# A change to a kernel

A Trainium2 kernel in raw Bass. Each change is traced through the code before it is run; then its result is given, and at the end why.

## The inputs

From the reference program:

~~~python
D_MODEL = 1024
BATCH = 1
SEQ = 512
DEPTH = 1
CHUNK = 64
N_META = 16
Q_BLOCK = 128
HEAD_DIM = 64
N_HEADS_FOX = 8
N_HEADS_SB = 8
WIDTH_FOX = N_HEADS_FOX * HEAD_DIM
WIDTH_SB = N_HEADS_SB * HEAD_DIM
D_FF = 2816
CONV_WIDTH = 3
EPS = 1e-6
SPLIT_SIZES = (WIDTH_FOX, WIDTH_FOX, WIDTH_FOX, N_HEADS_FOX,
               WIDTH_SB, WIDTH_SB, WIDTH_SB, D_MODEL, D_MODEL)
PROJ_WIDTH = sum(SPLIT_SIZES)
SPLIT_POINTS = tuple(sum(SPLIT_SIZES[:i + 1]) for i in range(len(SPLIT_SIZES) - 1))
GRID_W = 64
ATTN_HEADS = 8
ATTN_KV_HEADS = 2
ATTN_HEAD_DIM = 64
ATTN_WIDTH = ATTN_HEADS * ATTN_HEAD_DIM
KV_WIDTH = ATTN_KV_HEADS * ATTN_HEAD_DIM
ROPE_THETA = 10000.0
MLSTM_HEADS = 4
MLSTM_HEAD_DIM = 128
MLSTM_WIDTH = MLSTM_HEADS * MLSTM_HEAD_DIM
MLSTM_CHUNK = 64
CONV_WIDTH_2 = 5
N_GATES = 4 * MLSTM_HEADS
FORGET_BIAS_LO = 3.0
FORGET_BIAS_HI = 6.0
MIX_WIDTH = ATTN_WIDTH + MLSTM_WIDTH
IN_PROJ_WIDTH = ATTN_WIDTH + 2 * KV_WIDTH + 4 * MLSTM_WIDTH + N_GATES
def setup_inputs(seed=0):
    out = dict(first_inputs(seed))
    for name, value in second_inputs(seed + 1).items():
        if name != "x":
            out[name + "_2"] = value
    return out
def setup_inputs(seed=0):
    import zlib
    import numpy as np
    out = dict(_drawn_inputs(seed))
    spreads = {}
    factors = {'conv_b': 3.401,
     'b_ada_2': 2.848,
     'norm_mix_g_2': 8.0,
     'q_norm_g_2': 8.0,
     'k_norm_g_2': 8.0,
     'conv_b_2': 200.0,
     'mlstm_norm_g_2': 32.52,
     'norm_ffn_g_2': 6.052,
     'final_norm_g_2': 22.935}
    for name, (base, spread) in spreads.items():
        noise = np.random.default_rng([zlib.crc32(name.encode()), seed]).standard_normal(out[name].shape)
        drawn = base * np.exp(spread * noise) if base else spread * noise
        out[name] = jnp.asarray(drawn.astype(out[name].dtype))
    for name, factor in factors.items():
        out[name] = (out[name] * factor).astype(out[name].dtype)
    return out
~~~

## The kernel

This version passes the check below. Parts that the changes do not touch are left out, as marked.

~~~python
from contextlib import ExitStack
import numpy as np
import concourse.bass as bass
from concourse import mybir
F = mybir.dt.float32
R = mybir.dt.float32r
ALU = mybir.AluOpType
ACT = mybir.ActivationFunctionType
AX = mybir.AxisListType
P = 128
T1 = 528
Q0 = 12
TQ = T1 - Q0
T2 = 512
CH = 2048
# ... lines 16 to 37 left out
def _chunk(name, width):
    W_AT[name] = (sum(w for _, w in W_CHUNKS), width)
# ... lines 40 to 42 left out
for _n, _c in (("qa", 2), ("ka", 2), ("va", 2), ("qb", 2), ("kb", 2), ("vb", 2), ("ga", 4), ("gb", 4)):
    for _i in range(_c):
        _chunk((_n, _i), 2048)
for _i in range(4):
    _chunk(("woa", _i), 1024)
    _chunk(("wob", _i), 1024)
for _i in range(4):
    _chunk(("wout", _i), 2048)
for _i in range(22):
    _chunk(("up", _i), 2048)
for _i in range(22):
    _chunk(("down", _i), 1024)
for _i in range(96):
    _chunk(("ada", _i), 512)
for _n, _c in (("q2", 1), ("kq", 1), ("qk2", 4), ("o2", 2)):
    for _i in range(_c):
        _chunk((_n, _i), 2048)
for _n in ("wo2a", "wo2b"):
    for _i in range(4):
        _chunk((_n, _i), 1024)
_chunk(("q3", 0), 1024)
for _i in range(4):
    _chunk(("v5", _i), 1288)
_chunk(("gt2", 0), 1024)
for _i in range(22):
    _chunk(("gu2", _i), 2048)
for _i in range(22):
    _chunk(("down2", _i), 1024)
# ... lines 71 to 75 left out
ORDER += [("wout", _i) for _i in range(4)] + [("up", _i) for _i in range(22)] + [("down", _i) for _i in range(22)]
ORDER += [("q2", 0), ("kq", 0), ("q3", 0), ("v5", 0), ("v5", 1), ("gt2", 0), ("o2", 0), ("o2", 1)]
ORDER += [("qk2", _i) for _i in range(4)] + [("v5", 2), ("v5", 3)] + [("wo2a", _i) for _i in range(4)]
ORDER += [("wo2b", _i) for _i in range(4)] + [("gu2", _i) for _i in range(22)] + [("down2", _i) for _i in range(22)]
AT = {c: n for n, c in enumerate(ORDER)}
# ... lines 81 to 87 left out
for _s, _n, _l in (("mm_qk", 2, [("qa", 0), ("qa", 1), ("ka", 0), ("ka", 1), ("qb", 0), ("qb", 1), ("kb", 0), ("kb", 1)]),
                   ("mm_v", 5, [("va", 0), ("va", 1), ("vb", 0), ("vb", 1)]),
                   ("mm_gate", 2, [("ga", _i) for _i in range(4)] + [("gb", _i) for _i in range(4)]),
                   ("mm_y", 2, [("woa", _i) for _i in range(4)] + [("wob", _i) for _i in range(4)]), ("mm_wout", 2, [("wout", _i) for _i in range(4)]),
                   ("mm_up", 2, [("up", _i) for _i in range(22)]), ("mm_v5", 4, [("v5", _i) for _i in range(2)]),
                   ("mm_cv", 2, [("qk2", _i) for _i in range(4)]), ("mm_o2", 2, [("o2", _i) for _i in range(2)]),
                   ("mm_w2a", 2, [("wo2a", _i) for _i in range(4)]), ("mm_w2b", 2, [("wo2b", _i) for _i in range(4)]),
                   ("mm_gu", 2, [("gu2", _i) for _i in range(22)])):
    for _i, _c in enumerate(_l):
        USED[_c] = (_s, _n * (_i + 1))
# ... lines 98 to 110 left out
for _i in range(2):
    _n = AT["down2", _i]
# ... lines 113 to 122 left out
for _d, _n in enumerate(("down", "down2")):
    for _i in range(22):
        USED[_n, _i] = ("mm_dn", dn_count(_d, _i // 11, _i % 11, 3 if _i % 11 == 10 else 1))
# ... lines 126 to 131 left out
FILL_A += [("vb", _i, _t) for _i in range(2) for _t in range(5)]
# ... lines 133 to 136 left out
ADA_UP = [[48 + _i] for _i in range(22)]
# ... lines 138 to 144 left out
SEMS = (
# ... lines 146 to 151 left out
    "a_acc", "a_mv", "mod",
    "mm_gate", "ev_gate", "mm_y", "ev_y", "g_sum", "m_hi", "m_lo",
    "mm_wout", "ev_wo_a", "ev_wo_d", "rs_a", "rs_b",
    "mm_up", "up_c", "up_u", "up_gl", "up_a", "mm_dn", "an_hi", "an_lo", "ev_dn_a", "ev_dn_d", "ev_d2",
# ... lines 156 to 170 left out
def build(nc, W, XT, VECS, CONS, ROPE, OUT):
    with ExitStack() as ctx:
        S = {n: ctx.enter_context(nc.semaphore(n)) for n in SEMS + DMA_SEMS}
        count = [0]
        def sb(st, shape, dt=F, side=None):
            count[0] += 1
            return st.enter_context(nc.sbuf_tensor(f"t{count[0]}", shape, dt, side=side))
        ps = ctx.enter_context(nc.psum_tensor("ps", [P, 8, 512], F))
        psf = ps[:, :, :].rearrange("p b n -> p (b n)")
        wraw = sb(ctx, [P, NRAW, CH])
        whi = sb(ctx, [P, 2, CH], R)
        wlo = sb(ctx, [P, 2, CH], R)
        con = sb(ctx, [P, NCON])
        vec = sb(ctx, [P, NVEC])
        idr = sb(ctx, [P, P], R)
        mr_s = sb(ctx, [P, P], R)
        mr_tos = sb(ctx, [P, P], R)
        mr_s32 = sb(ctx, [P, 32], R)
        mr_l32 = sb(ctx, [P, 32], R)
        selr = sb(ctx, [P, 8], R)
# ... lines 191 to 195 left out
        gm2 = sb(ctx, [P, 8])
        condc = vec[:, VEC["c2"]:VEC["c2"] + 8]
        rst = sb(ctx, [P, T1])
        sq = [sb(ctx, [P, T1]) for _ in range(2)]
        tmp = [sb(ctx, [P, T1]) for _ in range(2)]
        b1 = ExitStack()
        xnh = sb(b1, [P, 8, T1], R)
        xnl = sb(b1, [P, 8, T1], R)
        oa = sb(b1, [P, 8, T1], R)
        oah, oal = oa[:, 0:4, :], oa[:, 4:8, :]
        s_x, s_fox, s_b, s_foxw = ExitStack(), ExitStack(), ExitStack(), ExitStack()
        xuh, xul = sb(s_x, [P, 8, T1], R, side="right"), oa
        s_x.close()
        qkb = sb(s_b, [P, 8, T1], side="right")
        vb = sb(s_b, [P, 5, 512], side="right")
        qka = sb(s_fox, [P, 8, T1])
        va = sb(s_fox, [P, 5, 512])
        ct = sb(s_fox, [P, T1], R)
        sel4 = sb(s_fox, [P, 256], R)
        fxb = [sb(s_foxw, [P, 2, T2]) for _ in range(2)]
        fxt = [sb(s_foxw, [P, 2, T2]) for _ in range(2)]
        fxmn, fxrs, fxri = (sb(s_foxw, [P, 36]) for _ in range(3))
        s_foxw.close()
        s_fox.close()
        s_sb, s_m1 = ExitStack(), ExitStack()
        ma = sb(b1, [P, 8, TQ])
        gt = [sb(b1, [P, TQ]) for _ in range(4)]
        obh, obl = oah, oal
        kp = [sb(s_sb, [P, 2, T2]) for _ in range(2)]
        kq = [sb(s_sb, [P, 2, T2]) for _ in range(2)]
        kt = sb(s_sb, [P, 2, T2])
        raw1 = [sb(s_sb, [P, 512]) for _ in range(3)]
        acc = [rst[:, 0:512], sq[0][:, 0:512], None, None]
        s_sb.close()
        s_b.close()
        mh = sb(s_m1, [P, 8, TQ], R, side="right")
        ml = sb(s_m1, [P, 8, TQ], R, side="right")
        s_m1.close()
        b1.close()
        s_f, s_u = ExitStack(), ExitStack()
        x2h = sb(s_f, [P, 8, TQ], R)
        x2l = sb(s_f, [P, 8, TQ], R)
        mo = sb(s_f, [P, 8, TQ])
        aF = sb(s_f, [P, 22, T2])
        raw2 = [sb(s_f, [P, 512]) for _ in range(3)]
        acc[2:4] = [sb(s_f, [P, 512])[:, :] for _ in range(2)]
        uc = [sb(s_u, [P, TQ]) for _ in range(2)]
# ... lines 243 to 250 stand in the diff
        hnh = sb(s_h, [P, 8, T2], R)
        hnl = sb(s_h, [P, 8, T2], R)
        s_h.close()
        yh = sb(b2, [P, 4, T2], R)
        yl = sb(b2, [P, 4, T2], R)
        S1 = sb(b2, [P, 4, T2])
        pm = [sb(b2, [P, T2]) for _ in range(2)] + [rst[:, 0:T2]]
        mb2 = sb(b2, [P, T2])
        dg = [sb(b2, [P, P]) for _ in range(2)]
        dcol = [sb(b2, [P, 8]) for _ in range(2)]
        scol = sb(b2, [P, 8])
        sb(b2, [P, 232])
        qkm = sb(b2, [P, 8, T2])
        v2 = sb(b2, [P, 4, 644])
        mrow = [sb(b2, [P, T2], R) for _ in range(2)]
        gcol, ncol = vec[:, 0:32], vec[:, VEC["bada"]:VEC["bada"] + 32]
        sig = sb(b2, [P, 4, T2])
        rowt = [sb(s_row, [4, T2]) for _ in range(6)]
        s_row.close()
        S_ = [sb(b2, [P, 4, T2]), S1]
        mb = [sb(b2, [P, T2]) for _ in range(2)] + [mb2]
        yah = sb(b2, [P, 4, T2], R, side="right")
        yal = sb(b2, [P, 4, T2], R, side="right")
        rope = sb(b2, [P, 4, T2])
        qk2 = sb(b2, [P, 6, T2])
        gqb = [rope[:, 2 * i:2 * i + 2, :] for i in range(2)]
        gqt = [sb(b2, [P, 2, T2]) for _ in range(2)]
        cols = vec[:, VEC["cw"]:VEC["cw"] + 176]
        gqmx, gqmn, gqrs, gqri = (cols[:, 32 * i:32 * i + 32] for i in range(4))
        rcq = cols[:, 128:168]
        cv = [rst[:, 0:T2 + 4], tmp[1][:, 0:T2 + 4]]
        r_sq = [sq[0][:, 0:T2], sq[1][:, 0:T2], rst[:, 0:T2]]
        r_rs = [tmp[i][:, 0:T2] for i in range(2)]
        hm = [sq[i][:, 0:T2] for i in range(2)]
        rb = [tmp[i][:, 0:T2] for i in range(2)]
        b2.close()
        b3 = ExitStack()
        s_g, s_z = ExitStack(), ExitStack()
        sb(s_g, [P, 3, T2])
        b12h, b12l = (sb(s_g, [P, 4, 256], R) for _ in range(2))
        s_g.close()
        aG = sb(b3, [P, 22, T2])
        b11h, b11l, t1h, t1l = (sb(s_z, [P, 4, 256], R) for _ in range(4))
        s_z.close()
        dh2, dl2 = [None] * 4, [None] * 4
        for v in (0, 2):
            dh2[v:v + 2] = [sb(b3, [P, T2], R) for _ in range(2)]
            dl2[v:v + 2] = [sb(b3, [P, T2], R) for _ in range(2)]
        b2xh, b2xl = (sb(b3, [P, 4, T2], R) for _ in range(2))
        t2h, t2l, t3h, t3l, t4h, t4l = (sb(b3, [P, 4, 256], R) for _ in range(6))
# ... lines 301 to 316 left out
        def bank(b, n, rows=slice(0, P), off=0):
# ... lines 318 to 344 left out
        def _(sp_):
# ... lines 346 to 375 left out
            for n in range(AT["ga", 0] + 10, AT["up", 0] + 2):
                weights(n)
            for i in range(22):
                weights(AT["up", i] + 2)
# ... lines 380 to 392 left out
        def _(po):
# ... lines 394 to 416 left out
        def _(pe):
# ... lines 418 to 457 left out
            def col_stat(src, n, b, first, rhs):
                for j, (a, _) in enumerate(col_tiles(n)):
                    ins = pe.matmul(bank(b, 1, off=j), src[:, a:a + 128], rhs, start=(first and j == 0), stop=True,
# ... lines 461 to 525 left out
            def fox_scores(n):
# ... lines 527 to 543 left out
                else:
                    p, t = divmod(n - 2, 4)
                    L = 128 * t + 128
# ... lines 547 to 626 left out
            def sb_scores(n):
# ... lines 628 to 646 left out
                else:
                    p, t = divmod(n - 2, 4)
                    L = 128 * t + 128
# ... lines 650 to 729 left out
            for n in range(20):
                fill_b(n)
                if n >= 2:
                    sb_values(n - 2)
                if 1 <= n <= 18:
                    sb_turn(n - 1, 0)
                if n + 1 < 18:
                    sb_scores(n + 1)
                if 1 <= n <= 18:
                    sb_turn(n - 1, 1)
            for f in range(20, 32):
                fill_b(f)
            for c in range(4):
                w = weights(AT["wout", c], 8)
                for i in range(2):
                    j = 2 * c + i
                    if j == 0:
                        pe.wait_ge(S["ev_gate"], 12)
                        pe.wait_ge(S["mod"], 1)
                    elif j == 1:
                        pe.wait_ge(S[evac_b(29)[0]], evac_b(29)[1])
                    else:
                        pe.wait_ge(S["ev_wo_a"] if j % 2 else S["ev_wo_d"], j // 2)
                    tile(w, i, 128, 8, mh, ml, 0, HQ, 2 * (j % 2), ("m_lo", 0) if j == 0 else None
                         ).then_inc(S["mm_wout"], 1)
            pe.wait_ge(S["ev_y"], 16)
            norm_sums(1, 4)
            norm_spread(1, 4)
            for c in range(22):
                w = weights(AT["up", c], 8)
                if c == 0:
                    pe.wait_ge(S["ev_wo_a"], 4)
                    pe.wait_ge(S["ev_wo_d"], 4)
                    for k in range(8):
                        pe.wait_ge(S["xl"], 17 + k)
                        for z, b in enumerate((0, 2)):
                            for q in range(2):
                                cols, a = slice(128 * z, 128 * z + 128), q * HQ[0]
                                ins = three(bank(b + q, HQ[q]), w[0][:, k, cols], w[1][:, k, cols],
                                            x2h[:, k, a:a + HQ[q]], x2l[:, k, a:a + HQ[q]], k == 0, k == 7)
                            if k == 7:
                                ins.then_inc(S["mm_up"], 1)
                        norm_sum_of(2, 6, k)
                    norm_spread(2, 6)
                    continue
                for i in range(2):
                    j = 2 * c + i
                    if j == 3:
# ... lines 778 to 783 stand in the diff
            def down(d, name, ah, al, free, beside=lambda g, c: None):
                for g in range(2):
                    for c in range(11):
                        u = 22 * g + 2 * c
                        n = AT[name, 11 * g + c]
                        pe.wait_ge(S["w_lo"], split_count(n))
                        parts = [(kk, m) for kk in range(2) for m in range(4)]
                        if c == 10:
                            parts = [(kk, m) for m in range(4) for kk in range(2)]
                        for z, (kk, m) in enumerate(parts):
                            k, i, b = 2 * c + kk, (u + kk) % 4, 4 * g + m
                            if (m == 0 and c < 10) or z < 2:
                                pe.wait_ge(S["an_lo"], 44 * d + u + kk + 1)
                            if c == 0 and kk == 0:
                                free(b)
                            o = W_OFF.get(n, 0) + 512 * kk + 128 * m
                            cols = slice(o, o + 128)
                            ins = three(bank(b, T2), whi[:, n % 2, cols], wlo[:, n % 2, cols], ah[i][:, :], al[i][:, :],
                                        k == 0, k == 21)
                            if (c < 10 and m == 3) or k == 21:
# ... lines 804 to 813 stand in the diff
                if g == 0 and c in (2, 9):
                    ada_sums(8 if c == 2 else 9, 7, 0 if c == 2 else 4)
                if g == 1 and c in (4, 9):
                    if c == 4:
                        pe.wait_ge(S["ev_dn_d"], 1)
                    ada_sums(10 if c == 4 else 11, 0, 0 if c == 4 else 4)
            down(0, "down", dh1, dl1, free_up, ada_beside)
            pe.wait_ge(S["ev_dn_d"], 1)
            pe.wait_ge(S["ev_dn_a"], 1)
            pe.wait_ge(S["mod"], 5)
            norm_sums(3, 0)
            norm_spread(3, 0)
            pe.wait_ge(S["ev_dn_d"], 2)
            pe.wait_ge(S["ev_dn_a"], 2)
            for k in range(8):
                norm_sum_of(4, 2, k)
            norm_spread(4, 2)
            w, w2 = weights(AT["q2", 0], 8), weights(AT["kq", 0], 8)
            pe.wait_ge(S["rst"], 4)
            for k in range(8):
                pe.wait_ge(S["xl"], 25 + k)
                for b, (x, c) in enumerate(((w2, 0), (w, 0), (w, 128))):
                    ins = three(bank(b, T2), x[0][:, k, c:c + 128], x[1][:, k, c:c + 128], hnh[:, k, :], hnl[:, k, :],
                                k == 0, k == 7)
                    if k == 7:
                        ins.then_inc(S["mm_q2"], 1)
            def rope_norm(n):
                pe.wait_ge(S["r_sq"], n + 1)
                if n >= 1:
                    pe.wait_ge(S["r_eps"], n)
                for t in range(4):
                    ins = pe.matmul(bank(6, 2, off=8 * n + 2 * t), r_sq[n % 3][:, 128 * t:128 * t + 128], C("hsel"),
                                    start=(t == 0), stop=True, skip_group_check=True)
                ins.then_inc(S["r_col"], 1)
            def rope_turn(n):
                pe.wait_ge(S["ev_q2"], n + 1)
                if n >= 1:
                    pe.wait_ge(S["r_y"], 3 * n - 2)
                pe.matmul(bank(7, T2), C("perm"), qk2[:, QT[n], :], start=True, stop=True).then_inc(S["r_pm"], 1)
            def v5_first(kh, ts):
                w = weights(AT["v5", kh], 4)
                for t in ts:
                    if kh == 0:
                        pe.wait_ge(S["ev_q2"], t + 1)
                    out, a = bank(t, 322), slice(128 * t, 128 * t + 128)
                    for k in range(4):
                        pe.matmul(out, hnh[:, 4 * kh + k, a], w[0][:, k, :], start=(kh == 0 and k == 0), stop=False)
                        pe.matmul(out, hnh[:, 4 * kh + k, a], w[1][:, k, :], start=False, stop=False)
# ... lines 862 to 1169 left out
        def _(ac):
            def split(n):
                if n >= len(ORDER):
                    return
                width = W_AT[ORDER[n]][1]
                if n >= 2:
                    ac.wait_ge(S[USED[ORDER[n - 2]][0]], USED[ORDER[n - 2]][1])
                ac.wait_ge(S[f"d_w{n % 2}"], 16 * (n // 2 + 1))
                o = W_OFF.get(n, 0)
                ac.activation(whi[:, n % 2, o:o + width], wraw[:, n % 2, 0:width], ACT.Copy).then_inc(S["w_hi"], 1)
            def square(i, k, src):
                n = NORM_N[i]
                if NORM_BY_PE[i]:
                    if k >= 2:
                        ac.wait_ge(S["col"], COL0[i] + k - 1)
                    ac.activation(sq[k % 2][:, 0:n], src, ACT.Square).then_inc(S["sq"], 1)
                elif k == 0:
                    ac.activation(rst[:, 0:n], src, ACT.Square).then_inc(S["sq"], 1)
                else:
                    if k >= 3:
                        ac.wait_ge(S["sum"], SUM0[i] + k - 2)
                    ac.activation(sq[k % 2][:, 0:n], src, ACT.Square).then_inc(S["sq"], 1)
# ... lines 1192 to 1265 left out
            def fox_exp(n):
# ... lines 1267 to 1273 left out
                else:
                    L = 128 * ((n - 2) % 4) + 128
# ... lines 1276 to 1279 left out
            def fox_turned(n):
                L = 512 if n < 2 else 128 * ((n - 2) % 4) + 128
# ... lines 1282 to 1318 left out
            def sb_sigmoids(n):
                if n < 2:
                    src, dst = bank(2 + 2 * n, T1), [b[n][:, :, :].rearrange("p a n -> p (a n)")[:, 0:T1] for b in (kp, kq)]
                else:
                    L = 128 * ((n - 2) % 4) + 128
                    src, dst = pair(2 + 2 * (n % 2), L), [b[n % 2][:, :, 0:L] for b in (kp, kq)]
# ... lines 1325 to 1329 left out
                ac.activation(dst[1], src, ACT.Sigmoid, scale=-1.0).then_inc(S["k_sg"], 1)
                ac.activation(dst[0], src, ACT.Sigmoid).then_inc(S["k_sg"], 1)
            def sb_turned(n):
                L = 512 if n < 2 else 128 * ((n - 2) % 4) + 128
# ... lines 1334 to 1347 left out
                ac.wait_ge(S["k_o"], p + 3)
                ac.activation(obh[:, p, :], qkb[:, p, :], ACT.Copy).then_inc(S["k_hi"], 1)
            def fill_b(f):
                kind, n = FILL_B[f]
                if kind == "gate":
                    if n >= 4:
                        ac.wait_ge(S["ev_y"] if n < 12 else S["g_sum"], n - 3 if n < 12 else n - 11)
                    ac.wait_ge(S["mm_gate"], n + 1)
                    ac.activation(halves(gt[n % 4][:, :]), pair(0 if f < 20 else (2, 4, 6)[(f - 20) % 3], TQ // 2),
                                  ACT.Sigmoid).then_inc(S["ev_gate"], 1)
                elif n >= 8:
                    ac.wait_ge(S["g_sum"], n - 7)
                    ac.activation(mh[:, n - 8, :], ma[:, n - 8, :], ACT.Copy).then_inc(S["m_hi"], 1)
            for n in range(20):
                if n % 2 == 0:
                    split(AT["ga", 0] + n // 2 + 1)
                if n < 18:
                    sb_sigmoids(n)
                fill_b(n)
                if n >= 2:
                    sb_out(n - 2)
                if 1 <= n <= 18:
                    sb_turned(n - 1)
                if n >= 17:
                    ob_high(n - 17)
            ob_high(3)
            for f in range(20, 32):
                if f % 2 == 0:
                    split(AT["ga", 0] + f // 2 + 1)
                fill_b(f)
            for c in range(4):
                split(AT["wout", c] + 1)
                for i in range(2):
                    j = 2 * c + i
                    if j % 2:
                        ac.wait_ge(S["mm_wout"], j + 1)
                        ac.activation(halves(mo[:, j, 0:TQ]), pair(2, TQ // 2), ACT.Copy).then_inc(S["ev_wo_a"], 1)
                        ac.wait_ge(S["ev_wo_a"], (j + 1) // 2)
                    else:
                        ac.wait_ge(S["ev_wo_d"], j // 2 + 1)
                    square(1, j, mo[:, j, 0:TQ])
            eps(1, 4)
            spread(1, 4)
            ac.wait_ge(S["sum"], SUM0[2])
            for k in range(8):
                ac.wait_ge(S["rs_b"], k + 1)
                ac.activation(x2h[:, k, :], h[:, k, Q0:T1], ACT.Copy, scale=V("g2", k)).then_inc(S["xh"], 1)
                square(2, k, h[:, k, Q0:T1])
# ... lines 1396 to 1415 stand in the diff
                    if v < 44:
                        narrow(0, v, dh1, aF, "up_a")
                if c % 11 == 10:
                    for m in range(4):
                        b = 4 * (c // 11) + m
                        if b % 2:
                            ac.wait_ge(S["mm_dn"], dn_count(0, c // 11, 10, m))
                            ac.activation(mo[:, b, 0:T2], bank(b, T2), ACT.Copy).then_inc(S["ev_dn_a"], 1)
                            ac.wait_ge(S["ev_dn_a"], (b + 1) // 2)
                        else:
                            ac.wait_ge(S["ev_dn_d"], b // 2 + 1)
                        square(3, b, mo[:, b, 0:T2])
            eps(3, 0)
            spread(3, 0)
            split(AT["kq", 0])
            ac.wait_ge(S["sum"], SUM0[4])
            for k in range(8):
                ac.wait_ge(S["rs_b"], 8 + k + 1)
                square(4, k, X(k))
            eps(4, 2)
            spread(4, 2)
            apply_norm(2, T2, lambda k: modc[:, k:k + 1], hnh)
            def evac_q(n):
                ac.wait_ge(S["mm_q2"], n + 1)
                ac.activation(qk2[:, QT[n], :], bank(QB[n], T2), ACT.Copy).then_inc(S["ev_q2"], 1)
            def rope_square(n):
                if n >= 3:
                    ac.wait_ge(S["r_col"], n - 2)
                ac.wait_ge(S["ev_q2"], n + 1)
                ac.activation(r_sq[n % 3], qk2[:, QT[n], :], ACT.Square).then_inc(S["r_sq"], 1)
            def rope_eps(n):
                a, z = CON["eps"]
                ac.wait_ge(S["r_col"], n + 1)
                ac.activation(rcq[:, 8 * n:8 * n + 8], bank(6, 8, off=8 * n), ACT.Identity, bias=con[:, a:z]
                              ).then_inc(S["r_eps"], 1)
            def evac_v5(c, t):
                if t % 2:
                    ac.wait_ge(S["mm_v5"], 5 + t if c == 0 else 10 + 2 * t)
                    ac.activation(v2[:, t, 322 * c:322 * c + 322], bank(t if c == 0 else (13 + t) % 2, 322), ACT.Copy
                                  ).then_inc(S["ev_v5_a"], 1)
            def gqa_exp(u):
                p, t = divmod(u, 4)
                ac.wait_ge(S["gq_mx"], 2 * u + 2)
                for x in range(2):
                    c, r = 2 * u + x, 8 + 8 * p + 2 * t + x
                    if u >= 2:
                        ac.wait_ge(S["gq_tr"], c - 3)
                    ac.activation(gqb[u % 2][:, x, :], bank(score_banks(u) + x, T2), ACT.Exp, bias=gqmn[:, c:c + 1],
# ... lines 1464 to 1654 left out
            def high(f, part):
# ... lines 1656 to 1658 left out
                src = (raw_[:, 0:1024], wsum[:, 0:2, :].rearrange("p a n -> p (a n)"), wsum[:, 2, :], raw_[:, 1024:CH])[part]
# ... lines 1660 to 1666 left out
                for r in runs:
                    at, a = 512 * fast_place(f, r[0]), 512 * (r[0] - bs[0])
                    ins = ac.activation(wfh[:, at:at + 512 * len(r)], src[:, a:a + 512 * len(r)], ACT.Copy)
# ... lines 1670 to 1712 left out
            for v in range(2):
                narrow(1, v, dh2, aG, "gu_a")
            for c in range(22):
                split(AT["down2", c] + 1)
                for v in (2 * c + 2, 2 * c + 3):
                    if v < 44:
                        narrow(1, v, dh2, aG, "gu_a")
# ... lines 1720 to 1727 left out
        def _(dv):
            def split(n):
                if n >= len(ORDER):
                    return
                width = W_AT[ORDER[n]][1]
                dv.wait_ge(S["w_hi"], split_count(n))
                o = W_OFF.get(n, 0)
                dv.tensor_tensor(wlo[:, n % 2, o:o + width], wraw[:, n % 2, 0:width], whi[:, n % 2, o:o + width].bitcast(F),
                                 ALU.subtract).then_inc(S["w_lo"], 1)
# ... lines 1737 to 1742 left out
            def norm_tiles(a, norm, n, src, gain, shift, xh, xl, k0=0, k1=8):
                def low(k):
                    dv.wait_ge(S["xh"], 8 * a + k + 9)
                    if shift is None:
                        dv.tensor_tensor(xl[:, k, 0:n], tmp[k % 2][:, 0:n], xh[:, k, 0:n].bitcast(F), ALU.subtract
                                         ).then_inc(S["xl"], 1)
                    else:
                        dv.scalar_tensor_tensor(out=xl[:, k, 0:n], in0=tmp[k % 2][:, 0:n], scalar=shift(k),
                                                in1=xh[:, k, 0:n].bitcast(F), op0=ALU.add, op1=ALU.subtract
                                                ).then_inc(S["xl"], 1)
                dv.wait_ge(S["rst"], norm + 1)
                for k in range(k0, k1):
                    if k >= 2:
                        dv.wait_ge(S["xl"], 8 * a + k + 7)
                    dv.scalar_tensor_tensor(out=tmp[k % 2][:, 0:n], in0=src(k), scalar=gain(k), in1=rst[:, 0:n],
# ... lines 1758 to 1762 left out
            dv.tensor_tensor(wlo[:, 0, 0:1024], wraw[:, 0, 0:1024], whi[:, 0, 0:1024].bitcast(F), ALU.subtract
                             ).then_inc(S["w_lo"], 1)
            dv.wait_ge(S["w_hi"], 2)
            dv.tensor_tensor(wlo[:, 0, 1024:CH], wraw[:, 0, 1024:CH], whi[:, 0, 1024:CH].bitcast(F), ALU.subtract
                             ).then_inc(S["w_lo"], 1)
            dv.wait_ge(S["d_vec"], 16)
            for k in range(8):
                dv.wait_ge(S["xh"], k + 1)
                dv.scalar_tensor_tensor(out=xul[:, k, :], in0=h[:, k, :], scalar=V("g0", k),
                                        in1=xuh[:, k, :].bitcast(F), op0=ALU.mult, op1=ALU.subtract
# ... lines 1773 to 1809 left out
            dv.scalar_tensor_tensor(out=cf, in0=cf, scalar=0.0, in1=cu, op0=ALU.min, op1=ALU.subtract
# ... lines 1811 to 1814 left out
            dv.tensor_tensor(ct[32:40, :], cs, ct[0:8, :].bitcast(F), ALU.subtract).then_inc(S["f_d"], 1)
# ... lines 1816 to 1826 left out
            def fox_normalise(n):
                c, k = (n, 1) if n < 2 else (2 * n, 2)
                L = 16 if n < 2 else 128 * ((n - 2) % 4) + 128
# ... lines 1830 to 1834 left out
            def fox_turned(n):
# ... lines 1836 to 1840 left out
                else:
                    L = 128 * ((n - 2) % 4) + 128
                    dv.tensor_copy(fxt[n % 2][:, 1, 0:L], bank(6, L)).then_inc(S["fx_pd"], 1)
            def fox_out(n):
                if n < 2:
                    dv.wait_ge(S["o_hi"], n + 1)
                    dv.tensor_tensor(oal[:, 2 * n:2 * n + 2, T2:T1],
                                     bank(7, 64).rearrange("p (a n) -> p a n", a=2)[:, :, 16:32],
                                     oah[:, 2 * n:2 * n + 2, T2:T1].bitcast(F), ALU.subtract).then_inc(S["o_lo"], 1)
                elif n % 4 == 1:
                    p = n // 4 - 1
                    dv.wait_ge(S["o_hi"], 3 + p)
                    dv.tensor_tensor(oal[:, p, 0:T2], bank(7, T2), oah[:, p, 0:T2].bitcast(F), ALU.subtract
# ... lines 1854 to 1873 left out
            def sb_weights(n):
# ... lines 1875 to 1883 left out
                else:
                    L = 128 * ((n - 2) % 4) + 128
# ... lines 1886 to 1892 left out
            def sb_turned(n):
# ... lines 1894 to 1897 left out
                else:
                    L = 128 * ((n - 2) % 4) + 128
                    dv.tensor_copy(kt[:, 1, 0:L], bank(6, L)).then_inc(S["k_td"], 1)
            def ob_low(p):
                dv.wait_ge(S["k_hi"], p + 1)
                dv.tensor_tensor(obl[:, p, :], qkb[:, p, :], obh[:, p, :].bitcast(F), ALU.subtract
# ... lines 1904 to 1916 left out
            def modulation(c0, c1, b, col, done):
                dv.wait_ge(S["a_mv"], done)
                dv.tensor_tensor(modc[:, c0:c1], bank(b, c1 - c0, off=col), V("bada", c0, c1 - c0), ALU.add
                                 ).then_inc(S["mod"], 1)
            def fill_b(f):
                kind, n = FILL_B[f]
                if kind == "y":
                    k, g, src = n % 8, gt[n % 4], pair(0 if f < 20 else (2, 4, 6)[(f - 20) % 3], TQ // 2)
                    dv.wait_ge(S["ev_gate"], n + 1)
                    dv.wait_ge(S["mm_y"], n + 1)
                    if n < 8:
                        dv.tensor_tensor(halves(ma[:, k, :]), halves(g[:, :]), src, ALU.mult).then_inc(S["ev_y"], 1)
                    else:
                        dv.tensor_tensor(halves(g[:, :]), halves(g[:, :]), src, ALU.mult).then_inc(S["ev_y"], 1)
                        dv.wait_ge(S["ev_y"], n + 1)
                        dv.tensor_tensor(ma[:, k, :], ma[:, k, :], g[:, :], ALU.add).then_inc(S["g_sum"], 1)
                        dv.wait_ge(S["g_sum"], k + 1)
                        dv.wait_ge(S["m_hi"], k + 1)
                        dv.tensor_tensor(ml[:, k, :], ma[:, k, :], mh[:, k, :].bitcast(F), ALU.subtract
                                         ).then_inc(S["m_lo"], 1)
            dv.wait_ge(S["cst"], 9)
            for n in range(20):
                if n % 2 == 0:
                    split(AT["ga", 0] + n // 2 + 1)
                if n < 18:
                    sb_weights(n)
                    for a in ada_to(n, 18):
                        ada(a)
                fill_b(n)
                if 1 <= n <= 18:
                    sb_turned(n - 1)
                if n >= 17:
                    ob_low(n - 17)
            ob_low(3)
            dv.wait_ge(S["ev_gate"], 12)
            modulation(0, 24, 1, 400, 6)
            dv.wait_ge(S["mod"], 1)
            dv.scalar_tensor_tensor(out=gm1[:, :], in0=modc[:, 8:16], scalar=1.0, in1=V("nm", 0, 8), op0=ALU.add,
                                    op1=ALU.mult).then_inc(S["mod"], 1)
            for f in range(20, 32):
                if f % 2 == 0:
                    split(AT["ga", 0] + f // 2 + 1)
                fill_b(f)
            for c in range(4):
                split(AT["wout", c] + 1)
                for i in range(2):
                    j = 2 * c + i
                    if j % 2 == 0:
                        dv.wait_ge(S["mm_wout"], j + 1)
                        dv.tensor_copy(halves(mo[:, j, 0:TQ]), pair(0, TQ // 2)).then_inc(S["ev_wo_d"], 1)
                    if j >= 2:
                        add(1, j - 1)
            add(1, 7)
            def x2_low(k):
                dv.wait_ge(S["xh"], 17 + k)
                dv.scalar_tensor_tensor(out=x2l[:, k, :], in0=h[:, k, Q0:T1], scalar=V("g2", k),
                                        in1=x2h[:, k, :].bitcast(F), op0=ALU.mult, op1=ALU.subtract).then_inc(S["xl"], 1)
            dv.wait_ge(S["rst"], 2)
            for k in range(8):
                dv.scalar_tensor_tensor(out=mo[:, k, :], in0=mo[:, k, :], scalar=V("g1", k), in1=rst[:, 0:TQ],
                                        op0=ALU.mult, op1=ALU.mult).then_inc(S["rs_a"], 1)
                dv.wait_ge(S["rs_a"], k + 1)
                dv.tensor_tensor(h[:, k, Q0:T1], h[:, k, Q0:T1], mo[:, k, :], ALU.add).then_inc(S["rs_b"], 1)
                if k >= 1:
# ... lines 1981 to 1992 stand in the diff
                dv.tensor_tensor(halves(c[:, :]), pair(2 * (j % 4), TQ // 2), halves(rst[:, 0:TQ]), ALU.mult
                                 ).then_inc(S["up_c"], 1)
                if i >= 1:
                    dv.wait_ge(S["up_a"], i)
                dv.wait_ge(S["up_c"], j + 1)
                dv.tensor_scalar(u[:, :], c[:, 4:TQ], V("cw", 3 * col + 2), V("cb", col), ALU.mult, ALU.add
                                 ).then_inc(S["up_u"], 1)
                dv.wait_ge(S["up_u"], 3 * j + 1)
                dv.scalar_tensor_tensor(out=u[:, :], in0=c[:, 3:TQ - 1], scalar=V("cw", 3 * col + 1), in1=u[:, :],
                                        op0=ALU.mult, op1=ALU.add).then_inc(S["up_u"], 1)
                dv.wait_ge(S["up_u"], 3 * j + 2)
                dv.scalar_tensor_tensor(out=u[:, :], in0=c[:, 2:TQ - 2], scalar=V("cw", 3 * col), in1=u[:, :],
                                        op0=ALU.mult, op1=ALU.add).then_inc(S["up_u"], 1)
                if part == 1:
                    for a in ADA_UP[i]:
                        ada(a)
# ... lines 2009 to 2021 stand in the diff
                    if v < 44:
                        narrow(0, v, dh1, dl1, aF)
                for a in ADA_DOWN[c]:
                    ada(a)
                if c == 10:
                    modulation(32, 40, 7, 0, 10)
                if c == 21:
                    modulation(40, 48, 0, 0, 12)
                    dv.wait_ge(S["mod"], 5)
                    dv.scalar_tensor_tensor(out=gm2[:, :], in0=modc[:, 32:40], scalar=1.0, in1=V("nf", 0, 8), op0=ALU.add,
                                            op1=ALU.mult).then_inc(S["mod"], 1)
                if c % 11 == 10:
                    for m in range(4):
                        b = 4 * (c // 11) + m
                        if b % 2 == 0:
                            dv.wait_ge(S["mm_dn"], dn_count(0, c // 11, 10, m))
                            dv.tensor_copy(mo[:, b, 0:T2], bank(b, T2)).then_inc(S["ev_dn_d"], 1)
                        if b >= 2:
                            add(3, b - 1)
            add(3, 7)
            dv.wait_ge(S["rst"], 4)
            for k in range(8):
                dv.scalar_tensor_tensor(out=mo[:, k, 0:T2], in0=mo[:, k, 0:T2], scalar=V("g3", k), in1=rst[:, 0:T2],
                                        op0=ALU.mult, op1=ALU.mult).then_inc(S["rs_a"], 1)
                dv.wait_ge(S["rs_a"], 9 + k)
                dv.tensor_tensor(X(k), X(k), mo[:, k, 0:T2], ALU.add).then_inc(S["rs_b"], 1)
            split(AT["kq", 0])
            norm_tiles(2, 4, T2, X, lambda k: gm1[:, k:k + 1], lambda k: modc[:, k:k + 1], hnh, hnl)
            dv.wait_ge(S["d_rope"], 16)
            def rope_tile(n):
                x, at, g = qk2[:, QT[n], :], 0 if n == 0 else 2, "kg" if n == 0 else "qg"
                dv.wait_ge(S["r_pm"], n + 1)
                dv.scalar_tensor_tensor(out=r_rs[n % 2], in0=bank(7, T2), scalar=V(g, 1), in1=rope[:, at + 1, :],
                                        op0=ALU.mult, op1=ALU.mult).then_inc(S["r_y"], 1)
                dv.scalar_tensor_tensor(out=x, in0=x, scalar=V(g), in1=rope[:, at, :], op0=ALU.mult, op1=ALU.mult
                                        ).then_inc(S["r_y"], 1)
                dv.wait_ge(S["r_y"], 3 * n + 2)
                dv.tensor_tensor(x, x, r_rs[n % 2], ALU.add).then_inc(S["r_y"], 1)
            def evac_v5(c, t):
                if t % 2 == 0:
                    dv.wait_ge(S["mm_v5"], 5 + t if c == 0 else 10 + 2 * t)
                    dv.tensor_copy(v2[:, t, 322 * c:322 * c + 322], bank(t if c == 0 else (13 + t) % 2, 322)
                                   ).then_inc(S["ev_v5_d"], 1)
            def evac_conv(j):
                x = cv[j % 2]
                dv.wait_ge(S["cv_c"], j + 1)
                dv.tensor_scalar(qkm[:, j, :], x[:, 0:T2], V("cw2", 5 * j), V("cb2", j), ALU.mult, ALU.add
                                 ).then_inc(S["cv_u"], 1)
# ... lines 2070 to 2073 left out
            def gate_rows(step):
                if step == 0:
# ... lines 2076 to 2080 left out
                    dv.scalar_tensor_tensor(out=G, in0=G, scalar=0.0, in1=Gu, op0=ALU.min, op1=ALU.subtract
# ... lines 2082 to 2090 left out
                if part == 0:
                    dv.tensor_tensor_scan(Br, lr, lr, 0.0, ALU.add, ALU.bypass).then_inc(S["row_t"], 1)
                    dv.wait_ge(S["row_t"], 4 * d + 1)
                    dv.tensor_tensor(ig, ig, B, ALU.subtract).then_inc(S["row_t"], 1)
# ... lines 2095 to 2140 left out
            for u in range(17):
# ... lines 2142 to 2151 left out
                if u == 7:
                    for d in range(2):
                        dv.wait_ge(S["mr_hi"], 3 + d)
                        dv.tensor_tensor(mrow[d][32:36, :], rowt[3 * d + 1][:, :], mrow[d][0:4, :].bitcast(F), ALU.subtract
# ... lines 2156 to 2164 left out
                if u >= 4 and u % 4 == 0:
                    p = u // 4 - 1
                    dv.wait_ge(S["o_hi"], 7 + p)
                    dv.tensor_tensor(yal[:, p, :], bank(7, T2), yah[:, p, :].bitcast(F), ALU.subtract
# ... lines 2169 to 2221 left out
            def tail(hd, phase):
# ... lines 2223 to 2236 left out
                if phase == 6:
                    dv.wait_ge(S["y_hi"], hd + 1)
                    dv.tensor_tensor(yl[:, hd, :], rb[0][:, :], yh[:, hd, :].bitcast(F), ALU.subtract
# ... lines 2240 to 2279 left out
            def low_z(k):
                s_ = modc[:, 24 + k:25 + k]
                dv.wait_ge(S["xh"], 33 + k)
                if k < 4:
                    for z, xh, xl in ((z11, b11h, b11l), (z12, b12h, b12l)):
                        ins = dv.scalar_tensor_tensor(out=xl[:, k, :], in0=z[:, k, :], scalar=s_, in1=xh[:, k, :].bitcast(F),
                                                      op0=ALU.add, op1=ALU.subtract)
                else:
                    ins = dv.scalar_tensor_tensor(out=b2xl[:, k - 4, :], in0=z_[:, k, :], scalar=s_,
                                                  in1=b2xh[:, k - 4, :].bitcast(F), op0=ALU.add, op1=ALU.subtract)
# ... lines 2290 to 2297 left out
            def sum_t(i):
                if i == 0:
                    dv.wait_ge(S["xs"], XS0[3] + 8)
                    dv.tensor_tensor(tf1, z12, z11, ALU.subtract).then_inc(S["xs"], 1)
                    return
                dv.wait_ge(S["xs"], XS0[3] + 8 + i)
                if i == 2:
                    dv.wait_ge(S["mod"], 7)
                for k in range(4):
                    s_ = dmod[:, k:k + 1] if i == 2 else modc[:, 28 + k:29 + k]
                    ins = dv.scalar_tensor_tensor(out=tfs[i][:, k, :], in0=z_[:, 4 + k, 0:256] if i == 3 else z_[:, 4 + k, 256:T2],
                                                  scalar=s_, in1=(tf1, z12, tf2)[i - 1][:, k, :], op0=ALU.add,
                                                  op1=ALU.subtract)
                ins.then_inc(S["xs"], 1)
            def low_t(i):
                dv.wait_ge(S["xh"], 41 + i)
                dv.tensor_tensor(tls[i][:, :, :], tfs[i], ths[i][:, :, :].bitcast(F), ALU.subtract).then_inc(S["xl"], 1)
            def sum_w(f, i):
# ... lines 2316 to 2323 left out
                out, x, y, op = ((wsum[:, 0, :], a21, a22, ALU.add), (wsum[:, 1, :], wsum[:, 0, :], a11, ALU.subtract),
                                 (wsum[:, 2, :], a12, wsum[:, 1, :], ALU.subtract), (a21, a11, a21, ALU.subtract))[i]
                dv.tensor_tensor(out, x, y, op).then_inc(S["gu_x"], 1)
            def low(f, part):
                bs = [b for b in range(7) if FAST_PART[b] == part]
                raw_ = wraw[:, (FAST0 + f) % 2, :]
                src = (raw_[:, 0:1024], wsum[:, 0:2, :].rearrange("p a n -> p (a n)"), wsum[:, 2, :], raw_[:, 1024:CH])[part]
                dv.wait_ge(S["w_hi"], split_count(FAST0 + f - 1) + part + 1)
                runs = [bs] if fast_place(f, bs[0]) + len(bs) <= 8 else [[b] for b in bs]
                for r in runs:
                    at, a = 512 * fast_place(f, r[0]), 512 * (r[0] - bs[0])
                    w_ = 512 * len(r)
                    ins = dv.tensor_tensor(wfl[:, at:at + w_], src[:, a:a + w_], wfh[:, at:at + w_].bitcast(F), ALU.subtract)
# ... lines 2337 to 2353 left out
            dv.tensor_tensor(dmod, modc[:, 28:32], modc[:, 24:28], ALU.subtract).then_inc(S["mod"], 1)
# ... lines 2355 to 2393 left out
            for v in range(2):
                narrow(1, v, dh2, dl2, aG)
            for c in range(22):
                split(AT["down2", c] + 1)
                for v in (2 * c + 2, 2 * c + 3):
                    if v < 44:
                        narrow(1, v, dh2, dl2, aG)
# ... lines 2401 to 2427 left out
def lay_out(i):
# ... lines 2429 to 2437 left out
    parts["up"] = _pairs(i["w_up"][0][:, 0:2816], i["w_up"][0][:, 2816:5632])
# ... lines 2439 to 2458 left out
    W = np.concatenate([parts[n][j] for (n, j), _ in W_CHUNKS])
# ... lines 2460 to 2484 left out
def constants():
# ... lines 2486 to 2501 left out
    src = np.where(m % 32 < 16, m + 16, m - 16)
    sgn = np.where(m % 32 < 16, -1.0, 1.0)
    pm = np.zeros((128, 128))
    pm[src, m] = sgn
# ... lines 2506 to 2526 left out
def kernel(**inputs):
# ... lines 2528 to 2533 left out
    out = nc.dram_tensor("out_0", (8, 128, T2), F, kind="ExternalOutput").ap()
# ... lines 2535 to 2538 left out
~~~

## The check

Each version is built for the chip and then run in the instruction-level simulator with its race detector on. The run must end, and the outputs must be finite and agree with the reference within bounds. A version can fail by a data race, a semaphore race, a deadlock, NaN or inf, wrong values, a read of memory that it has not written, or a refusal by the build. The simulator fills memory that was never written with NaN and refuses most reads of bytes that still belong to an earlier tile.

## Change 1, to the kernel above

~~~diff
--- before.py
+++ after.py
@@ -243,8 +243,10 @@
         uu = [sb(s_u, [P, T2]) for _ in range(2)]
         s_u.close()
         s_d = ExitStack()
-        dh1 = [sb(s_d, [P, T2], R) for _ in range(4)]
-        dl1 = [sb(s_d, [P, T2], R) for _ in range(4)]
+        dh1, dl1 = ([None] * 2 + [sb(s_d, [P, T2], R) for _ in range(2)] for _ in range(2))
+        sb(s_d, [P, 16])
+        for _i in range(2):
+            dh1[_i], dl1[_i] = sb(s_d, [P, T2], R), sb(s_d, [P, T2], R)
         s_d.close()
         s_f.close()
         b2, s_h, s_row = ExitStack(), ExitStack(), ExitStack()
@@ -778,6 +780,8 @@
                         pe.wait_ge(S["rst"], 3)
                     if j >= 4:
                         pe.wait_ge(S["up_c"], j - 3)
+                    if j == 40:
+                        pe.wait_ge(S["mod"], 3)
                     if j in (20, 36):
                         ada_sums(6 + j // 30, 1, 400 + 4 * (j // 30))
                     tile(w, i, 128, 8, x2h, x2l, 0, HQ, 2 * (j % 4)).then_inc(S["mm_up"], 1)
@@ -804,10 +808,8 @@
                                 ins.then_inc(S["mm_dn"], 1)
                         beside(g, c)
             def free_up(b):
-                if b % 4 == 0:
-                    pe.wait_ge(S["up_c"], 44)
-                if b == 1:
-                    pe.wait_ge(S["mod"], 3)
+                if b % 2 == 0:
+                    pe.wait_ge(S["up_c"], 41 + b // 2)
                 if b == 7:
                     pe.wait_ge(S["mod"], 4)
             def ada_beside(g, c):
@@ -1396,20 +1398,21 @@
             split(AT["up", 1])
             eps(2, 6)
             spread(2, 6)
-            for i in range(22):
-                if i > 0:
-                    split(AT["up", i] + 1)
-                ac.wait_ge(S["up_u"], 6 * i + 3)
-                ac.activation(uu[0][:, :], uu[0][:, :], ACT.Gelu_apprx_tanh).then_inc(S["up_gl"], 1)
             def narrow(d, v, ah, src, made):
                 if v >= 4:
                     ac.wait_ge(S["mm_dn"], dn_used(d, v - 4))
                 if d == 1 and v < 4:
                     ac.wait_ge(S["mm_gu"], fast_done(NFAST - 1, 2))
-                ac.wait_ge(S[made], v % 22 + 1 if v >= 4 or d == 1 else 22)
+                ac.wait_ge(S[made], 22 if v in (2, 3) and d == 0 else v % 22 + 1)
                 ac.activation(ah[v % 4][:, :], src[:, v % 22, :], ACT.Copy).then_inc(S["an_hi"], 1)
-            for v in range(2):
-                narrow(0, v, dh1, aF, "up_a")
+            for i in range(22):
+                if i > 0:
+                    split(AT["up", i] + 1)
+                if i == 21:
+                    narrow(0, 0, dh1, aF, "up_a")
+                    narrow(0, 1, dh1, aF, "up_a")
+                ac.wait_ge(S["up_u"], 6 * i + 3)
+                ac.activation(uu[0][:, :], uu[0][:, :], ACT.Gelu_apprx_tanh).then_inc(S["up_gl"], 1)
             for c in range(22):
                 split(AT["down", c] + 1)
                 for v in (2 * c + 2, 2 * c + 3):
@@ -1981,12 +1984,21 @@
                     x2_low(k - 1)
             x2_low(7)
             split(AT["up", 1])
+            def narrow(d, v, ah, al, src):
+                dv.wait_ge(S["an_hi"], 44 * d + v + 1)
+                dv.tensor_tensor(al[v % 4][:, :], src[:, v % 22, :], ah[v % 4][:, :].bitcast(F), ALU.subtract
+                                 ).then_inc(S["an_lo"], 1)
             dv.wait_ge(S["rst"], 3)
             for j in range(44):
                 i, part = j // 2, j % 2
                 u, c, col = uu[part], uc[part], i + 22 * part
                 if part == 0 and i > 0:
                     split(AT["up", i] + 1)
+                if j == 36:
+                    modulation(24, 32, 1, 400, 8)
+                if j == 42:
+                    narrow(0, 0, dh1, dl1, aF)
+                    narrow(0, 1, dh1, dl1, aF)
                 if j >= 2:
                     dv.wait_ge(S["up_u"], 3 * j - 3)
                 dv.wait_ge(S["mm_up"], j + 1)
@@ -2009,13 +2021,6 @@
                     dv.wait_ge(S["up_u"], 3 * j + 3)
                     dv.wait_ge(S["up_gl"], i + 1)
                     dv.tensor_tensor(aF[:, i, :], uu[0][:, :], u[:, :], ALU.mult).then_inc(S["up_a"], 1)
-            modulation(24, 32, 1, 400, 8)
-            def narrow(d, v, ah, al, src):
-                dv.wait_ge(S["an_hi"], 44 * d + v + 1)
-                dv.tensor_tensor(al[v % 4][:, :], src[:, v % 22, :], ah[v % 4][:, :].bitcast(F), ALU.subtract
-                                 ).then_inc(S["an_lo"], 1)
-            for v in range(2):
-                narrow(0, v, dh1, dl1, aF)
             for c in range(22):
                 split(AT["down", c] + 1)
                 for v in (2 * c + 2, 2 * c + 3):
~~~

### Trace

1. Hunks in order.
 - Allocation: `dh1`, `dl1` entries 2 and 3 come first, then a `[P, 16]` pad, then entries 0 and 1.
 - PE up loop: `if j == 40: pe.wait_ge(S["mod"], 3)`.
 - `free_up`: waits `up_c` at 41 + b//2 for even b; the `mod` 3 wait at b = 1 is gone.
 - ACT: `narrow` is defined before the up loop, and v = 0, 1 run at i = 21 with a lower `up_a` threshold.
 - DVE, before and inside the up loop: `narrow` moves up, `modulation(24, 32, 1, 400, 8)` runs at j == 36, and v = 0, 1 run at j == 42.
 - DVE, after the loop: the old `modulation`, definition and v = 0, 1 calls are removed.

2. Allocation. Does dh1[0] lie over live `uc` or `uu`? `s_u` holds two tiles of 516 × 4 = 2064 B and two of 2048 B, 8224 B in all, or 8256 B if each tile is rounded up to 32 B. `s_d` starts where `s_u` started: four tiles of 2048 B make 8192, and the 64 B pad makes 8256. Entries 0 and 1 begin there, at or past the end of `s_u`. With that rounding the fit is exact. Growth is 64 B per partition. The generator yields two separate lists, so `dh1` and `dl1` do not alias.

3. Entries 2 and 3 do overlie `uc` and `uu`. ACT waits `22 if v in (2, 3) and d == 0`. The 22nd `up_a` comes from the last multiply, which waits `up_u` 3j+3 and `up_gl` 22; those cover the convolution reads of `uc` and the Gelu in `uu[0]`. DVE writes dl1[2] only after `an_hi` 3, which follows that same wait. The overlay is ordered.

4. Its last readers are the wout matmuls, counted by `mm_wout`. Both evacuations wait for those counts before the norm and the up phase, long before `up_a` 1. No live reader remains.

5. Early narrowing, ACT at i = 21: v = 0 waits `up_a` 1 and v = 1 waits `up_a` 2, the counts for aF[:, 0] and aF[:, 1]. DVE waits `an_hi` 1 and 2 at j == 42. Could these two engines block each other? To reach i = 21, ACT needs `up_u` 6·20+3 = 123, posted in DVE trip j = 40. Its split of down 0 needs `mm_up` 42, which is tile 41, and PE's tile 41 needs `up_c` 38. All are available before DVE's trip 42. DVE there needs only `w_hi` and `an_hi`, both issued by ACT before it waits for `up_u` 129. No cycle.

6. Thresholds for the other calls: d = 1 still gets v % 22 + 1, and d = 0 with v ≥ 4 is unchanged. `an_lo` still rises in the order v = 0, 1, 2, and so on, so `44 * d + u + kk + 1` in `down` keeps its meaning.

7. `free_up`: tiles 40, 41, 42 and 43 use bank pairs starting at 0, 2, 4 and 6. The waits are b = 0: 41, b = 2: 42, b = 4: 43, b = 6: 44, each matching the DVE read of that pair. Odd banks come later on the same queue, after the even bank's wait. The removed `mod` 3 wait at b = 1 is replaced by the one before tile 40.

8. The `mod` count: `modulation(0, 24...)` gives 1, `gm1` gives 2, and the moved call gives 3. The later calls still give 4, 5 and 6.

9. Can the new DVE wait for `a_mv` 8 at j == 36 hang? PE calls `ada_sums(7, 1, 404)` in its trip 36, after `up_c` 33; DVE has by then posted 36. The visible `ADA_UP` entries begin `48 + i`, so chunks 56 to 63 come with i = 8 to 15, before j = 36. The body of `ada_sums` is left out; the printed lines show no cycle. PE's wait for `mod` 3 at j = 40 follows DVE trip 36, so it is met too.

10. Which PE writes touch bank 1 around the moved read? `modulation(24, 32, 1, 400, 8)` reads bank 1, columns 400 to 407. PE's trip 36 reads:
 `ada_sums(6 + j // 30, 1, 400 + 4 * (j // 30))`
 `tile(w, i, 128, 8, x2h, x2l, 0, HQ, 2 * (j % 4))`
 With j = 36, 2·(36 % 4) = 0, so tile 36 fills the pair of banks 0 and 1, 258 columns each. It is issued directly after the sums that raise `a_mv` to 8.

11. Is the DVE read ordered against tile 36? Before it, DVE passes `split(AT["up", 18] + 1)`, the split of chunk up 19. ACT's half waits `USED` of up 17, `mm_up` 36, which is tile 35. The previous DVE trip waited `mm_up` 36, again tile 35. The wait for tile 36, `dv.wait_ge(S["mm_up"], j + 1)` at 37, comes after the modulation in program order. PE has no wait between its sums and tile 36 that names `mod`. The new wait, at j == 40, protects tile 40 and what PE issues after it, not tile 36. So DVE may read bank 1 while tile 36 writes it.

12. Do disjoint columns close this? The columns are 400–407 against 0–257, so the values survive: tile 36's starting matmul clears written-bits, not data. The Trainium skill's PSUM page states, however, that a TensorE write and a VectorE access to one bank and quadrant collide even at disjoint columns, and that guarding must be by bank. Both accesses here span all the quadrants. In the old order, the read followed DVE's `mm_up` 44 wait, and bank 1's next writer waited for `mod` 3. Both edges existed; now the edge from tile 36 to the read is missing.

13. Schedule: PE can run up to three tiles ahead of DVE's evacuation, so tile 36 may already be finished in a given run. That is timing, not an ordering edge.

14. Weighing: allocation, early narrowing, counters and `free_up` close. The unordered pair is PE's tile 36 write to bank 1 and DVE's modulation read of bank 1 after `a_mv` 8. The forecast is a data race by PSUM bank conflict in up trip 36; the remaining doubt is whether the detector judges by bank or by bytes.

Verdict before the run: it fails with a data race (chance of passing: 23 in 100).

### Result

The version failed with a data race.

~~~text
PsumBankConflict: PSUM bank conflict (core 0): DVE READ(ps) and the earlier PE WRITE(ps) both use PSUM bank 1, partitions 0-31, and nothing orders them: the earlier instruction is PE instruction #5321 and engine DVE is only synchronized with PE instructions through #5281.
Prior Instruction I-6528 :  PE Matmult out=[dt.float32@ps_set+512:[[4096, 128], [1, 258]]] in=[dt.float32r@t55_set+2838:[[4128, 128], [1, 258]], dt.float32r@t2_set+3328:[[4096, 128], [1, 128]]] start_tensor_calc=False stop_tensor_calc=False tile_size=(128, 128) tile_position=(0, 0) 
Current Instruction I-15631 : DVE TensorTensor wait:S[a_mv]>=8 out=[dt.float32@t15_set+24:[[48, 128], [1, 8]]] in=[dt.float32@ps_set+912:[[4096, 128], [1, 8]], dt.float32@t5_set+241:[[346, 128], [1, 8]]] op=AluOpType.add  update:S[mod]++1
~~~

## Trying a fix

Steps 10 to 12 found it. PE `I-6528` writes bank 1 (`ps_set+512`, 258 columns) at k = 5 of tile 36; DVE `I-15631` reads 912 = 512 + 400 after only `a_mv` 8. The read must follow `mm_up` 37, which trip 36 waits for.

~~~diff
--- before.py
+++ after.py
@@ -1995,5 +1995,5 @@
                 if part == 0 and i > 0:
                     split(AT["up", i] + 1)
-                if j == 36:
+                if j == 37:
                     modulation(24, 32, 1, 400, 8)
                 if j == 42:
~~~

At j == 37, DVE has passed trip 36's wait for `mm_up` 37, so tile 36 has finished. Tiles 37 to 39 use banks 2 to 7, and tile 40 waits for `mod` 3, so bank 1 is quiet. The order and counts of `mod` stay, and PE reaches tile 36 without `mod` 3, so no cycle appears. The early narrowing and `free_up` were not reached by the failing run; a hidden overlap there is the main remaining risk. Chance of passing: 87 in 100.

The patched version passed the check.

The run confirms that the read at j == 37, behind trip 36's wait for `mm_up` 37, clears the conflict; the patched version was not run on a chip. The patch cures the fault and keeps the early modulation, giving up only the overlap of that read with tile 36 and one trip of lead before tile 40. The early narrowing, the new layout and `free_up` passed together with it, and none was tested alone.

## Why change 1 failed

The deciding rule, which the Trainium skill's PSUM page gives, is that accesses by two engines have to be kept apart by bank and 32-partition quadrant, not by columns. Before the change, the read followed the `mm_up` 44 wait, and `free_up` held bank 1 at `mod` 3. If the two accesses overlap on a chip, the page gives a `PSUM_COLLISION` error and wrong read data; not run.

The trace in hindsight. The forecast was right. Steps 10, 11 and 12 decided it, and they hold: the write to the bank, the missing edge and the bank rule. Step 9 rests partly on the left-out body of `ada_sums`, and step 4 guesses which older tiles lie under the new entries. The pass of the patched version agrees with both but does not test either alone. The first result settles the closing doubt "whether the detector judges by bank or by bytes": it reports the conflict by bank for disjoint columns.

To carry over. When a PSUM read is moved earlier into a loop that rotates banks, find which matmuls write that bank around the new place and check that waits order each of them before or after the read, even where the columns are disjoint. A semaphore raised by the matmuls that made the data does not cover a tile issued after them.
